# A change to a kernel

A Trainium2 kernel in Tile. Each change is traced through the code before it is run; then its result is given, and at the end why.

## The inputs

From the reference program:

~~~python
D_MODEL = 1024
BATCH = 1
SEQ = 512
DEPTH = 2
CTX_LEN = 256
GRID_W = 64
A_WIDTH = 512
A_GROUPS = 4
CHUNK = 128
B_HEADS = 8
B_QK_DIM = 64
B_V_DIM = 2 * B_QK_DIM
B_WIDTH = B_HEADS * B_V_DIM
QK_COLS = 2 * B_HEADS * B_QK_DIM
Q_BLOCK = 128
ROPE_THETA = 10000.0
C_WIDTH = 512
CONV_W = 3
N_BRANCH = 3
D_FF = 2816
EPS = 1e-6
A_U = 0
A_V = A_U + A_WIDTH
B_Q = A_V + A_WIDTH
B_K = B_Q + QK_COLS
B_V = B_K + QK_COLS
C_IN = B_V + B_WIDTH
GATE = C_IN + 3 * C_WIDTH
IN_COLS = GATE + N_BRANCH * D_MODEL
kernel_name = 'hybrid_sgu_diffattn_shortconv_dit'
_drawn_inputs = setup_inputs
def setup_inputs(seed: int = 0) -> dict:
    key = jax.random.key(seed)
    ks = jax.random.split(key, 32)
    D = D_MODEL
    def nrm(k, shape, scale):
        return jax.random.normal(k, shape, jnp.float32) * scale
    return {
        'x': nrm(ks[0], (BATCH, SEQ, D), 1.0),
        'c': nrm(ks[1], (BATCH, D), 1.0),
        'ctx': nrm(ks[2], (BATCH, CTX_LEN, D), 1.0),
        'c_ctx': nrm(ks[3], (D,), 1.0),
        'ada_w': nrm(ks[4], (DEPTH, D, 6 * D), 0.5 * D ** -0.5),
        'ada_b': nrm(ks[5], (DEPTH, 6 * D), 0.02),
        'norm1_g': 1.0 + nrm(ks[6], (DEPTH, D), 0.02),
        'norm2_g': 1.0 + nrm(ks[7], (DEPTH, D), 0.02),
        'w_in': nrm(ks[8], (DEPTH, D, IN_COLS), D ** -0.5),
        'sgu_ln_g': 1.0 + nrm(ks[9], (DEPTH, A_WIDTH), 0.02),
        'sgu_w': nrm(ks[10], (DEPTH, A_GROUPS, CHUNK, CHUNK), CHUNK ** -0.5),
        'sgu_b': 1.0 + nrm(ks[11], (DEPTH, A_GROUPS, CHUNK), 0.02),
        'q_norm_g': 1.0 + nrm(ks[12], (DEPTH, B_QK_DIM), 0.02),
        'k_norm_g': 1.0 + nrm(ks[13], (DEPTH, B_QK_DIM), 0.02),
        'lam_q1': nrm(ks[14], (DEPTH, B_QK_DIM), 0.1),
        'lam_k1': nrm(ks[15], (DEPTH, B_QK_DIM), 0.1),
        'lam_q2': nrm(ks[16], (DEPTH, B_QK_DIM), 0.1),
        'lam_k2': nrm(ks[17], (DEPTH, B_QK_DIM), 0.1),
        'subln_g': 1.0 + nrm(ks[18], (DEPTH, B_V_DIM), 0.02),
        'conv_w': nrm(ks[19], (DEPTH, CONV_W, C_WIDTH), CONV_W ** -0.5),
        'w_br_a': nrm(ks[20], (DEPTH, A_WIDTH, D), A_WIDTH ** -0.5),
        'w_br_b': nrm(ks[21], (DEPTH, B_WIDTH, D), B_WIDTH ** -0.5),
        'w_br_c': nrm(ks[22], (DEPTH, C_WIDTH, D), C_WIDTH ** -0.5),
        'w_out': nrm(ks[23], (DEPTH, D, D), D ** -0.5),
        'ffn_up': nrm(ks[24], (DEPTH, D, 2 * D_FF), D ** -0.5),
        'ffn_conv_w': nrm(ks[25], (DEPTH, CONV_W, 2 * D_FF), CONV_W ** -0.5),
        'ffn_conv_b': nrm(ks[26], (DEPTH, 2 * D_FF), 0.02),
        'ffn_down': nrm(ks[27], (DEPTH, D_FF, D), D_FF ** -0.5),
    }
def setup_inputs(seed=0):
    import zlib
    import numpy as np
    out = dict(_drawn_inputs(seed))
    spreads = {}
    factors = {'norm1_g': 4.613,
     'norm2_g': 17.838,
     'sgu_ln_g': 50.845,
     'sgu_b': 50.054,
     'q_norm_g': 32.15,
     'k_norm_g': 27.687,
     'lam_q1': 3.558,
     'lam_k1': 11.266,
     'lam_q2': 3.613,
     'lam_k2': 4.852,
     'subln_g': 200.0,
     'ffn_conv_b': 21.031}
    for name, (base, spread) in spreads.items():
        noise = np.random.default_rng([zlib.crc32(name.encode()), seed]).standard_normal(out[name].shape)
        drawn = base * np.exp(spread * noise) if base else spread * noise
        out[name] = __import__('jax').numpy.asarray(drawn.astype(out[name].dtype))
    for name, factor in factors.items():
        out[name] = (out[name] * factor).astype(out[name].dtype)
    return out
~~~

## The kernel

This version passes the check below. Parts that the changes do not touch are left out, as marked.

~~~python
import math
import numpy as np
import concourse.bass as bass
import concourse.tile as tile
from concourse import mybir
from concourse.masks import make_identity
F32 = mybir.dt.float32
F32R = mybir.dt.float32r
I32 = mybir.dt.int32
AF = mybir.ActivationFunctionType
ALU = mybir.AluOpType
AX = mybir.AxisListType
PSUM = bass.MemoryType.PSUM
DRAM = bass.MemoryType.DRAM
NL, NC, T, D = 512, 256, 768, 1024
NH, QD, VD = 8, 64, 128
FF = 2816
NFT = FF // 128
EPS = 1e-6
GROUPS = [(0, 8), (8, 16), (16, 22)]
C_U, C_VS, C_Q, C_K, C_V, C_C, C_G = 0, 512, 1024, 2048, 3072, 4096, 5632
PC_ADAB, PC_N1, PC_N2, PC_CW, PC_FW, PC_FB, PC_SUB, PC_LNG = 0, 48, 56, 64, 76, 208, 252, 253
PC_N = 257
RW_QG, RW_KG, RW_QS, RW_KS, RW_LAM, RW_N = 0, 64, 128, 192, 256, 512
N_HALF = 2 * (NH * 3 + 12 + 4 + 4 + 24 + 8 + 8 + 8 + 44 + 24)
N_ADA = 2 * 12 * 4
def weave(*gens):
    act = [[g, 0.0, float(tot)] for g, tot in gens]
    while act:
        act.sort(key=lambda e: e[1] / e[2])
        e = act[0]
        try:
            e[1] += next(e[0])
        except StopIteration:
            act.remove(e)
class Stream:
    def __init__(self, nc, dram, pool, rbufs, sbufs):
        self.nc, self.dram, self.pool = nc, dram, pool
        self.rbufs, self.sbufs = rbufs, sbufs
        self.keys, self.loaded, self.split = [], 0, 0
        self.raw, self.hl = {}, {}
    def load_to(self, n):
        n = min(n, N_HALF)
        while self.loaded < n:
            i = self.loaded
            t = self.pool.tile([128, 1024], F32, tag="wraw", bufs=self.rbufs, name="wraw")
            self.nc.sync.dma_start(t, self.dram[i])
            self.raw[i] = t
            self.loaded += 1
    def split_to(self, n):
        n = min(n, N_HALF)
        while self.split < n:
# ... lines 53 to 55 left out
            hi = self.pool.tile([128, 1024], F32R, tag="whi", bufs=self.sbufs, name="whi")
            lo = self.pool.tile([128, 1024], F32R, tag="wlo", bufs=self.sbufs, name="wlo")
# ... lines 58 to 60 left out
            self.split += 1
    def take(self, *key):
        i = len(self.keys)
        self.keys.append(key)
        self.split_to(i + 2)
        self.load_to(i + 2 + self.rbufs)
        return self.hl.pop(i)
class Raw:
    def __init__(self, nc, dram, pool, bufs):
        self.nc, self.dram, self.pool, self.bufs = nc, dram, pool, bufs
        self.keys, self.loaded, self.raw = [], 0, {}
    def load_to(self, n):
        while self.loaded < min(n, N_ADA):
            i = self.loaded
            t = self.pool.tile([128, 1024], F32, tag="araw", bufs=self.bufs, name="araw")
            self.nc.sync.dma_start(t, self.dram[i])
            self.raw[i] = t
            self.loaded += 1
    def take(self, *key):
        i = len(self.keys)
        self.keys.append(key)
        self.load_to(i + 1)
        return self.raw.pop(i)
class Net:
    def __init__(self, tc, d, out):
        self.tc, self.nc, self.d, self.out = tc, tc.nc, d, out
    def rsqrt(self, pool, v, n, tag):
        nc = self.nc
        y = pool.tile([128, n], F32, tag=tag + "y", bufs=1, name="rsy")
        t = pool.tile([128, n], F32, tag=tag + "t", bufs=1, name="rst")
        nv = pool.tile([128, n], F32, tag=tag + "n", bufs=1, name="rsn")
        nc.vector.tensor_scalar(y.bitcast(I32), v.bitcast(I32), 1, None, ALU.logical_shift_right)
        nc.vector.tensor_scalar(y.bitcast(I32), y.bitcast(I32), -1, 0x5F3759DF, ALU.mult, ALU.add)
        nc.vector.tensor_scalar(nv, v, -0.5, None, ALU.mult)
        for _ in range(3):
            nc.vector.tensor_tensor(t, y, y, ALU.mult)
            nc.vector.tensor_tensor(t, t, nv, ALU.mult)
            nc.vector.scalar_tensor_tensor(y, t, 1.5, y, ALU.add, ALU.mult)
        return y
    def split(self, hi, lo, x):
        self.nc.scalar.copy(hi, x)
        self.nc.vector.tensor_tensor(lo, x, hi.bitcast(F32), ALU.subtract)
    def gemm(self, w, ks, xs, segs, pss, c0=0, first=True, last=True):
        nc = self.nc
        hi, lo = w
        n = len(ks)
        for i, k in enumerate(ks):
            hh = hi[:, (c0 + k) * 128:(c0 + k + 1) * 128]
            hl = lo[:, (c0 + k) * 128:(c0 + k + 1) * 128]
            xh, xl = xs[k]
            st, sp = first and i == 0, last and i == n - 1
            for (o, m, _), ps in zip(segs, pss):
                nc.tensor.matmul(ps[:, :m], lhsT=hh, rhs=xh[:, o:o + m], start=st, stop=False)
                nc.tensor.matmul(ps[:, :m], lhsT=hh, rhs=xl[:, o:o + m], start=False, stop=False)
            for (o, m, _), ps in zip(segs, pss):
                nc.tensor.matmul(ps[:, :m], lhsT=hl, rhs=xh[:, o:o + m], start=False, stop=sp)
    def fm(self, key, ks=None, xs=None, segs=None, w=None, c0=0):
        segs = segs or self.segs
        w = w or self.ws.take(*key)
        pss = [self.mm.tile([128, 512], F32, tag="mm", name="mm") for _ in segs]
        self.gemm(w, ks or list(range(8)), xs or self.h, segs, pss, c0)
        return pss
    def ada_chunk(self, l, n):
        nc = self.nc
        ps = self.mm.tile([128, 512], F32, tag="mm", name="mm")
# ... lines 126 to 135 left out
        rows = self.small.tile([2, 512], F32, tag="adarow", bufs=1, name="adarow")
        nc.scalar.copy(rows, ps[0:2, :])
        pt = self.mm.tile([128, 512], F32, tag="mm", name="mm")
# ... lines 139 to 145 left out
    def ada_chunks(self, lst):
        for l, n in lst:
            yield from self.ada_chunk(l, n)
    def scales(self, l, which):
        nc = self.nc
        g = self.pc[l][:, (PC_N1, PC_N2)[which]:(PC_N1, PC_N2)[which] + 8]
        b0 = 24 * which
        res = []
        for s in range(2):
            a = self.small.tile([128, 8], F32, tag=f"A{s}", bufs=2, name="acol")
            nc.vector.scalar_tensor_tensor(a, self.mod[l][s][:, b0 + 8:b0 + 16], 1.0, g, ALU.add, ALU.mult)
            res.append((a, self.mod[l][s][:, b0:b0 + 8]))
        return res
    def sq_acc(self, pool, k, x, n):
        nc = self.nc
        if k == 0:
            self.acc = pool.tile([128, T], F32, tag="nacc", bufs=1, name="nacc")
            nc.scalar.activation(self.acc[:, :n], x[:, :n], AF.Square)
        else:
            s = pool.tile([128, T], F32, tag="nsq", bufs=2, name="nsq")
            nc.scalar.activation(s[:, :n], x[:, :n], AF.Square)
            nc.vector.tensor_tensor(self.acc[:, :n], self.acc[:, :n], s[:, :n], ALU.add)
    def norm(self, pool, l, which, xt, segs):
# ... lines 169 to 171 left out
        v = self.small.tile([128, 6], F32, tag="nv", bufs=1, name="nv")
        for b0 in range(0, nb, 4):
            b1 = min(nb, b0 + 4)
            ps = self.mm.tile([128, 512], F32, tag="mm", name="mm")
# ... lines 176 to 184 left out
        for b0 in range(0, nb, 4):
            b1 = min(nb, b0 + 4)
            ps = self.mm.tile([128, 512], F32, tag="mm", name="mm")
# ... lines 188 to 192 left out
        for k in range(8):
            hh = self.slots.tile([128, T], F32R, tag=f"H{2 * k}", name="hh")
            hl = self.slots.tile([128, T], F32R, tag=f"H{2 * k + 1}", name="hl")
            t = pool.tile([128, T], F32, tag="nsq", bufs=2, name="nt")
# ... lines 197 to 203 left out
            for o, m, s in segs:
                a, b = sc[s]
                nc.vector.scalar_tensor_tensor(hl[:, o:o + m], t[:, o:o + m], b[:, k:k + 1],
                                               hh[:, o:o + m].bitcast(F32), ALU.add, ALU.subtract)
            self.h.append((hh, hl))
            yield 3000
    def attn_setup(self, l, pool):
        nc = self.nc
        rl = self.slots.tile([128, T], F32, tag="B7", name="rl")
        row = rl[:, 0:RW_N]
        nc.sync.dma_start(row, self.d["rows"][l:l + 1, :].to_broadcast([128, RW_N]))
        cs = self.slots.tile([128, T], F32, tag="B0", name="cs")[:, 0:512].rearrange("p (i b c) -> p i b c", i=2, b=4)
        nc.sync.dma_start(cs, self.d["rope"])
        self.cosg = pool.tile([128, 2, 8, 64], F32, tag="cosg", name="cosg")
        self.sing = pool.tile([128, 2, 8, 64], F32, tag="sing", name="sing")
        self.gqk = pool.tile([128, 2, 64], F32, tag="gqk", name="gqk")
        nc.vector.tensor_scalar(row[:, RW_QG:RW_QG + 64], row[:, RW_QG:RW_QG + 64], -0.125, None, ALU.mult)
        nc.vector.tensor_scalar(row[:, RW_QS:RW_QS + 64], row[:, RW_QS:RW_QS + 64], -0.125, None, ALU.mult)
        nc.vector.tensor_copy(self.gqk, row[:, 0:128].rearrange("p (q c) -> p q c", q=2))
        for i, (tab, r0) in enumerate(((self.cosg, RW_QG), (self.sing, RW_QS))):
            for q in range(2):
                for a in range(2):
                    nc.gpsimd.tensor_tensor(
                        tab[:, q].rearrange("p (b a) c -> p b a c", a=2)[:, :, a, :], cs[:, i],
                        row[:, r0 + 64 * q:r0 + 64 * q + 64].unsqueeze(1).to_broadcast([128, 4, 64]), ALU.mult)
        lt = rl[:, 512:640].rearrange("p (i c) -> p i c", i=2)
        lam = row[:, RW_LAM:RW_LAM + 256].rearrange("p (i s c) -> p i s c", i=2, s=2)
        nc.vector.tensor_tensor(lt, lam[:, :, 0, :], lam[:, :, 1, :], ALU.mult)
        ls = pool.tile([128, 2], F32, tag="ls", name="ls")
        nc.vector.tensor_reduce(ls, lt, AX.X, ALU.add)
        nc.scalar.activation(ls, ls, AF.Exp)
        self.neglam = self.small.tile([128, 1], F32, tag="neglam", bufs=2, name="neglam")
        lam_init = 0.8 - 0.6 * math.exp(-0.3 * l)
        nc.vector.tensor_scalar(self.neglam, ls[:, 1:2], ls[:, 0:1], -lam_init, ALU.subtract, ALU.add)
    def proj(self, l, h, pool, st):
        nc = self.nc
        wa = self.ws.take("qk", l, h, 0)
        wb = self.ws.take("qk", l, h, 1)
        zs = pool.tile([128, 2, 6, 128], F32, tag="zs", bufs=1, name="zs")
        ss = pool.tile([128, 3, 8], F32, tag="ss", bufs=1, name="ss")
        for b in range(6):
            ps = self.mm.tile([128, 512], F32, tag="mm", name="mm")
            for k in range(8):
# ... lines 247 to 249 left out
                sl = slice(b * 128, b * 128 + 128)
                nc.tensor.matmul(ps[:, :256], lhsT=hh[:, sl], rhs=hi[:, c:c + 256], start=(k == 0), stop=False)
                nc.tensor.matmul(ps[:, :256], lhsT=hh[:, sl], rhs=lo[:, c:c + 256], start=False, stop=False)
                nc.tensor.matmul(ps[:, :256], lhsT=hl[:, sl], rhs=hi[:, c:c + 256], start=False, stop=(k == 7))
                if k == 3:
                    yield 1300
            nc.scalar.copy(zs[:, :, b, :], ps[:, :256].rearrange("p (q c) -> p q c", q=2))
            if b % 2:
                c = b // 2
                sq = pool.tile([128, 2, 256], F32, tag="rt", bufs=2, name="sq")
                nc.scalar.activation(sq, zs[:, :, 2 * c:2 * c + 2, :].rearrange("p q b c -> p q (b c)"), AF.Square)
                nc.vector.tensor_reduce(ss[:, c, :], sq.rearrange("p q (s c) -> p (q s) c", c=64), AX.X, ALU.add)
            yield 1300
        ssf = ss.rearrange("p c s -> p (c s)")
        nc.vector.tensor_scalar(ssf, ssf, 1.0 / QD, EPS, ALU.mult, ALU.add)
        r = self.rsqrt(pool, ssf, 24, "qk")
        w = self.ws.take("v", l, h)
        zv = self.slots.tile([128, T], F32, tag="B0", name="zv")
        for o, m, _ in ((0, 512, 0), (512, 256, 1)):
            ps = self.mm.tile([128, 512], F32, tag="mm", name="mm")
            for q in range(4):
                self.gemm(w, [2 * q, 2 * q + 1], self.h, ((o, m, 0),), (ps,), first=(q == 0), last=(q == 3))
                if q < 3:
                    yield 2.6 * m
            nc.scalar.copy(zv[:, o:o + m], ps[:, :m])
            yield 2.6 * m
        vh = pool.tile([128, 6, 128], F32R, tag="vh", bufs=2, name="vh")
        vl = pool.tile([128, 6, 128], F32R, tag="vl", bufs=2, name="vl")
        qT = pool.tile([128, 2, 2, T], F32R, tag="qT", bufs=1, name="qT")
        kT = [self.slots.tile([128, T], F32R, tag=f"B{1 + a}", name="kT") for a in range(2)]
        for c in range(3):
            zn = zs[:, :, 2 * c:2 * c + 2, :].rearrange("p q b (a e) -> p q (b a) e", a=2)
            rr = r[:, 8 * c:8 * c + 8].rearrange("p (q s) -> p q s", q=2)
            nc.vector.tensor_tensor(zn, zn, rr.unsqueeze(3).to_broadcast([128, 2, 4, 64]), ALU.mult)
            y = pool.tile([128, 2, 4, 64], F32, tag="ry", bufs=1, name="ry")
            if c < 2:
                t2 = pool.tile([128, 2, 4, 64], F32, tag="rt", bufs=2, name="rt")
                cg, sg = self.cosg[:, :, 4 * c:4 * c + 4, :], self.sing[:, :, 4 * c:4 * c + 4, :]
                nc.vector.tensor_tensor(t2[:, :, :, 0:32], zn[:, :, :, 32:64], sg[:, :, :, 0:32], ALU.mult)
                nc.vector.tensor_tensor(t2[:, :, :, 32:64], zn[:, :, :, 0:32], sg[:, :, :, 32:64], ALU.mult)
                nc.vector.tensor_tensor(y, zn, cg, ALU.mult)
                nc.gpsimd.tensor_tensor(y, y, t2, ALU.add)
            else:
                nc.vector.tensor_tensor(y, zn, self.gqk.unsqueeze(2).to_broadcast([128, 2, 4, 64]), ALU.mult)
            qk = pool.tile([128, 2, 4, 192], F32R, tag="qks", bufs=1, name="qks")
            nc.scalar.copy(qk[:, 0].rearrange("p s (v e) -> p s v e", v=3)[:, :, 0::2, :],
                           y[:, 0].unsqueeze(2).to_broadcast([128, 4, 2, 64]))
            nc.scalar.copy(qk[:, 1, :, 0:64], y[:, 1])
            nc.vector.tensor_tensor(qk[:, :, :, 64:128], y, qk[:, :, :, 0:64].bitcast(F32), ALU.subtract)
            yield 100
            t0 = c * 256
            for v in range(3):
                if v < 2 and c == 2 and l == 1:
                    continue
                pt = self.tp.tile([128, 512], F32, tag="T", name="T")
                for a in range(2):
                    for b in range(2):
                        src = qk[:, 0, 2 * b + a, 64 * v:64 * v + 128] if v < 2 else qk[:, 1, 2 * b + a, 0:128]
                        nc.tensor.transpose(pt[:, (2 * a + b) * 128:(2 * a + b + 1) * 128], src.bitcast(F32), self.ident)
                if v < 2:
                    nc.scalar.copy(qT[:, v, :, t0:t0 + 256], pt.rearrange("p (a t) -> p a t", a=2))
                else:
                    for a in range(2):
                        nc.scalar.copy(kT[a][:, t0:t0 + 256], pt[:, 256 * a:256 * a + 256])
            yield 800
        for b0, nb in ((0, 4), (4, 2)):
            pt = self.tp.tile([128, 512], F32, tag="T", name="T")
            for b in range(nb):
                nc.tensor.transpose(pt[:, b * 128:(b + 1) * 128], zv[:, (b0 + b) * 128:(b0 + b + 1) * 128], self.ident)
            pv = pt[:, :nb * 128].rearrange("p (b e) -> p b e", b=nb)
            nc.scalar.copy(vh[:, b0:b0 + nb, :], pv)
            nc.vector.tensor_tensor(vl[:, b0:b0 + nb, :], pv, vh[:, b0:b0 + nb, :].bitcast(F32), ALU.subtract)
        st["q"], st["k"], st["vh"], st["vl"] = qT, kT, vh, vl
        yield 500
    def scores(self, st, t0, k0, nk):
        nc = self.nc
        mn = self.small.tile([128, 2], F32, tag="mn", bufs=2, name="mn")
        sm = self.small.tile([128, 2], F32, tag="sm", bufs=2, name="sm")
        p = []
        for a in range(2):
            s = self.sp.tile([128, 1024], F32, tag="S", name="S")
            for v in range(2):
                for o in range(0, nk, 512):
                    m = min(512, nk - o)
                    nc.tensor.matmul(s[:, o:o + m], lhsT=st["q"][:, v, a, t0:t0 + 128],
                                     rhs=st["k"][a][:, k0 + o:k0 + o + m], start=(v == 0), stop=(v == 1))
            nc.vector.tensor_reduce(mn[:, a:a + 1], s[:, :nk], AX.X, ALU.min)
            pa = self.slots.tile([128, T], F32, tag=f"B{3 + a + 2 * (st['n'] % 2)}", name="pa")
            nc.scalar.activation(pa[:, :nk], s[:, :nk], AF.Exp, bias=mn[:, a:a + 1], scale=-1.0,
                                 accum_out=sm[:, a:a + 1])
            p.append(pa)
        st["n"] += 1
        rc = self.small.tile([128, 2], F32, tag="rc", bufs=2, name="rc")
        nc.vector.reciprocal(rc, sm)
        c1 = self.small.tile([128, 1], F32, tag="c1", bufs=2, name="c1")
        nc.vector.tensor_tensor(c1, rc[:, 1:2], self.neglam, ALU.mult)
        nc.gpsimd.tensor_scalar(p[0][:, :nk], p[0][:, :nk], rc[:, 0:1], None, ALU.mult)
        nc.vector.scalar_tensor_tensor(p[1][:, :nk], p[1][:, :nk], c1, p[0][:, :nk], ALU.mult, ALU.add)
        return p[1]
    def to_at(self, st, a, nk, j, pool):
        nc = self.nc
        if j == 0:
            st["ah"] = pool.tile([128, 6, 256], F32R, tag="ah", bufs=1, name="ah")
            st["al"] = pool.tile([128, 6, 256], F32R, tag="al", bufs=1, name="al")
        for b0 in range(0, nk // 128, 4):
            nb = min(4, nk // 128 - b0)
            pt = self.tp.tile([128, 512], F32, tag="T", name="T")
# ... lines 357 to 363 left out
    def av(self, st, kt0, nkt, yb, t0):
        nc = self.nc
        po = self.tp.tile([128, 512], F32, tag="T", name="T")
        for i in range(nkt):
            vh, vl = st["vh"][:, kt0 + i, :], st["vl"][:, kt0 + i, :]
            nc.tensor.matmul(po[:, :256], lhsT=vh, rhs=st["ah"][:, i, :], start=(i == 0), stop=False)
            nc.tensor.matmul(po[:, :256], lhsT=vh, rhs=st["al"][:, i, :], start=False, stop=False)
            nc.tensor.matmul(po[:, :256], lhsT=vl, rhs=st["ah"][:, i, :], start=False, stop=(i == nkt - 1))
        nc.scalar.copy(yb[:, t0:t0 + 256], po[:, :256])
    def attn(self, l, h, pool, st):
        yb = self.slots.tile([128, T], F32, tag=f"A{h}", name="yb")
        self.yb[h] = yb
        st["n"] = 0
        todo = []
        seq = [(0, 0, T), (128, 0, T), (256, 0, T), (384, 0, T)]
        if l == 0:
            seq += [(512, 512, NC), (640, 512, NC)]
        def fin(i, a):
            t0, k0, nk = seq[i]
            self.to_at(st, a, nk, i % 2, pool)
            if i % 2:
                return True
            return False
        pend = None
        for i, (t0, k0, nk) in enumerate(seq):
            a = self.scores(st, t0, k0, nk)
            yield 3.4 * nk / 768 * 512
            if pend is not None:
                pi, pa = pend
                if fin(pi, pa):
                    yield 500
                    tt, kk, nn = seq[pi]
                    self.av(st, kk // 128, nn // 128, yb, tt - 128)
                    yield 2000 * nn / 768
                else:
                    yield 500
            pend = (i, a)
        pi, pa = pend
        fin(pi, pa)
        yield 500
        tt, kk, nn = seq[pi]
        self.av(st, kk // 128, nn // 128, yb, tt - 128)
        yield 2000
    def subln(self, l, pool):
        nc = self.nc
        segs = self.segs
        nb = sum(s[1] for s in segs) // 128
        n = nb * 128
        v = pool.tile([128, 8 * nb], F32, tag="sv", name="sv")
        for h in range(8):
            s = self.slots.tile([128, T], F32, tag="B7", name="ssq")
            nc.scalar.activation(s[:, :n], self.yb[h][:, :n], AF.Square)
            for b0 in range(0, nb, 4):
                b1 = min(nb, b0 + 4)
                ps = self.mm.tile([128, 512], F32, tag="mm", name="mm")
                for b in range(b0, b1):
                    nc.tensor.matmul(ps[:, (b - b0) * 128:(b - b0 + 1) * 128], lhsT=s[:, b * 128:(b + 1) * 128],
                                     rhs=self.ones, start=True, stop=True)
                nc.vector.tensor_scalar(v[:, h * nb + b0:h * nb + b1],
                                        ps.rearrange("p (b c) -> p b c", c=128)[:, 0:b1 - b0, 0],
                                        1.0 / VD, EPS, ALU.mult, ALU.add)
            yield 1300
        r = self.rsqrt(pool, v, 8 * nb, "sl")
        for h in range(8):
            for o, m, _ in segs:
                ps = self.mm.tile([128, 512], F32, tag="mm", name="mm")
                for b in range(m // 128):
                    i = h * nb + o // 128 + b
                    nc.tensor.matmul(ps[:, b * 128:(b + 1) * 128], lhsT=r[:, i:i + 1].to_broadcast([128, 128]),
                                     rhs=self.ident, start=True, stop=True)
                nc.vector.scalar_tensor_tensor(self.yb[h][:, o:o + m], self.yb[h][:, o:o + m], self.subg,
                                               ps[:, :m], ALU.mult, ALU.mult)
            yield 1300
    def conv(self, dst, src, w, bias, segs, srcs=None):
        nc = self.nc
        for i, (o, m, _) in enumerate(segs):
            s = src[:, o:o + m] if srcs is None else srcs[i][:, :m]
            if bias is None:
                nc.scalar.activation(dst[:, o:o + m], s, AF.Identity, scale=w[1])
            else:
                nc.scalar.activation(dst[:, o:o + m], s, AF.Identity, scale=w[1], bias=bias)
            nc.vector.scalar_tensor_tensor(dst[:, o + 1:o + m], s[:, :m - 1], w[0], dst[:, o + 1:o + m],
                                           ALU.mult, ALU.add)
            nc.vector.scalar_tensor_tensor(dst[:, o:o + m - 1], s[:, 1:], w[2], dst[:, o:o + m - 1],
                                           ALU.mult, ALU.add)
    def branch_c(self, l, pool):
        nc = self.nc
        segs = self.segs
        n = sum(s[1] for s in segs)
        pc = self.pc[l]
        self.yc = []
        for i in range(4):
            pg = self.fm(("c", l, 1, i))
            gc = self.slots.tile([128, T], F32, tag="B4", name="gc")
            for (o, m, _), ps in zip(segs, pg):
                nc.scalar.copy(gc[:, o:o + m], ps[:, :m])
            yield 7800
            px = self.fm(("c", l, 2, i))
            p = self.slots.tile([128, T], F32, tag="B5", name="cp")
            for (o, m, _), ps in zip(segs, px):
                nc.vector.tensor_tensor(p[:, o:o + m], gc[:, o:o + m], ps[:, :m], ALU.mult)
            c = self.slots.tile([128, T], F32, tag="B6", name="cc")
            self.conv(c, p, [pc[:, PC_CW + 4 * j + i:PC_CW + 4 * j + i + 1] for j in range(3)], None, segs)
            yield 7800
            pb = self.fm(("c", l, 0, i))
            for (o, m, _), ps in zip(segs, pb):
                nc.vector.tensor_tensor(c[:, o:o + m], c[:, o:o + m], ps[:, :m], ALU.mult)
            yh = pool.tile([128, T], F32R, tag="yk", name="yh")
            yl = pool.tile([128, T], F32R, tag="yk", name="yl")
            self.split(yh[:, :n], yl[:, :n], c[:, :n])
            self.yc.append((yh, yl))
            yield 7800
    def branch_a(self, l, pool):
        nc = self.nc
        segs = self.segs
        n = sum(s[1] for s in segs)
        nb = n // 128
        pc = self.pc[l]
        wst = pool.tile([128, 4, 128], F32, tag="wst", name="wst")
        nc.sync.dma_start(wst, self.d["wst"][l])
        bb = pool.tile([128, 4, 128], F32, tag="bb", name="bb")
        nc.sync.dma_start(bb, self.d["sgub"][l:l + 1].to_broadcast([128, 4, 128]))
        vg = []
        for i in range(4):
            pv = self.fm(("vs", l, i))
            v = self.slots.tile([128, T], F32, tag=f"B{i}", name="vg")
            for (o, m, _), ps in zip(segs, pv):
                nc.scalar.activation(v[:, o:o + m], ps[:, :m], AF.Gelu_apprx_tanh)
            vg.append(v)
            yield 7800
        vt = pool.tile([128, 6, 512], F32, tag="vt", name="vt")
        mv = pool.tile([128, 6, 2], F32, tag="mv", name="mv")
        self.ya = []
        us = {}
        def ugate(g):
            pu = self.fm(("u", l, g))
            u = self.slots.tile([128, T], F32, tag=("B4", "B5")[g % 2], name="ug")
            for (o, m, _), ps in zip(segs, pu):
                nc.scalar.activation(u[:, o:o + m], ps[:, :m], AF.Gelu_apprx_tanh)
            us[g] = u
        ugate(0)
        yield 7800
        for b in range(nb):
            pt = self.mm.tile([128, 512], F32, tag="mm", name="mm")
# ... lines 508 to 510 left out
            st6 = pool.tile([128, 6], F32, tag="st6", bufs=2, name="st6")
            nc.vector.bn_stats(st6, vt[:, b, :])
            nc.vector.bn_aggr(mv[:, b, :], st6)
        ve = pool.tile([128, nb], F32, tag="ve", name="ve")
# ... lines 515 to 520 left out
        for g in range(4):
            mx = self.slots.tile([128, T], F32, tag=("B6", "B7")[g % 2], name="mx")
            lng = pc[:, PC_LNG + g:PC_LNG + g + 1]
            for o, m, _ in segs:
                ps = self.mm.tile([128, 512], F32, tag="mm", name="mm")
# ... lines 526 to 533 left out
            yh = pool.tile([128, T], F32R, tag="yk", name="yh")
            yl = pool.tile([128, T], F32R, tag="yk", name="yl")
# ... lines 536 to 541 left out
    def gate(self, l, b, j, pool):
        nc = self.nc
        pg = self.fm(("g", l, b, j))
        s = pool.tile([128, T], F32, tag="t1", bufs=2, name="sg")
        for (o, m, _), ps in zip(self.segs, pg):
            nc.scalar.activation(s[:, o:o + m], ps[:, :m], AF.Sigmoid)
        return s
    def merge_ac(self, l, pool):
        nc = self.nc
        segs = self.segs
        n = sum(s[1] for s in segs)
        self.mp = []
        for j in range(8):
            sa = self.gate(l, 0, j, pool)
            yield 7800
            w = self.ws.take("wac", l, j)
            pa = self.fm(None, ks=[0, 1, 2, 3], xs=self.ya, w=w, c0=0)
            mp = self.slots.tile([128, T], F32, tag=f"B{j}", name="mp")
            for (o, m, _), ps in zip(segs, pa):
                nc.vector.tensor_tensor(mp[:, o:o + m], sa[:, o:o + m], ps[:, :m], ALU.mult)
            pcx = self.fm(None, ks=[0, 1, 2, 3], xs=self.yc, w=w, c0=4)
            yield 7800
            sc = self.gate(l, 2, j, pool)
            for (o, m, _), ps in zip(segs, pcx):
                nc.vector.tensor_tensor(sc[:, o:o + m], sc[:, o:o + m], ps[:, :m], ALU.mult)
            nc.gpsimd.tensor_tensor(mp[:, :n], mp[:, :n], sc[:, :n], ALU.add)
            self.mp.append(mp)
            yield 7800
    def merge_b(self, l, pool):
        nc = self.nc
        segs = self.segs
        n = sum(s[1] for s in segs)
        ybs = []
        for h in range(8):
            yh = pool.tile([128, T], F32R, tag="yk", name="ybh")
            yl = pool.tile([128, T], F32R, tag="yk", name="ybl")
# ... lines 578 to 580 left out
        for j in range(8):
# ... lines 582 to 587 left out
            mh = self.slots.tile([128, T], F32R, tag=f"A{j}", name="mh")
            ml = self.slots.tile([128, T], F32R, tag=f"B{j}", name="ml")
# ... lines 590 to 592 left out
    def residual(self, x, pss, g, j, segs):
        for (o, m, s), ps in zip(segs, pss):
            self.nc.vector.scalar_tensor_tensor(x[:, o:o + m], ps[:, :m], self.mod[self.l][s][:, g + j:g + j + 1],
                                                x[:, o:o + m], ALU.mult, ALU.add)
    def w_out(self, l, pool, tmp, xt):
        n = sum(s[1] for s in self.segs)
        for j in range(8):
            po = self.fm(("wo", l, j), xs=self.m)
            self.residual(xt[j], po, 16, j, self.segs)
            self.sq_acc(tmp, j, xt[j], n)
            yield 7800
    def ffn(self, l, pool, xt, after):
        nc = self.nc
        segs = self.segs
        n = sum(s[1] for s in segs)
        pc = self.pc[l]
        for gi, (j0, j1) in enumerate(GROUPS):
            act = []
            for j in range(j0, j1):
                cs = []
                for v in range(2):
                    pu = self.fm(("up", l, v, j))
                    c = pool.tile([128, T], F32, tag=f"c{v}", bufs=2, name="cv")
# ... lines 616 to 623 left out
                ah = self.slots.tile([128, T], F32R, tag=f"A{j - j0}", name="ah")
                al = self.slots.tile([128, T], F32R, tag=f"B{j - j0}", name="al")
# ... lines 626 to 633 left out
    def run(self):
        tc, nc, d = self.tc, self.nc, self.d
        S_FULL, S_LAT = ((0, 512, 0), (512, 256, 1)), ((0, 512, 0),)
        def psum_all():
            return tc.tile_pool(name="mm", bufs=8, space=PSUM)
        def run(g):
            for _ in g:
                pass
        with tc.tile_pool(name="const", bufs=1) as const, tc.tile_pool(name="w", bufs=1) as wp, \
                tc.tile_pool(name="slots", bufs=1) as slots, tc.tile_pool(name="scr", bufs=1, space=DRAM) as scr:
            self.slots, self.small = slots, const
            cc = const.tile([128, 8, 2], F32, name="cc")
            nc.sync.dma_start(cc, d["cc"])
            self.silu = const.tile([128, 8, 2], F32, name="silu")
            nc.scalar.activation(self.silu, cc, AF.Silu)
            self.ws = Stream(nc, d["w"], wp, 2, 3)
            self.ast = Raw(nc, d["ada"], wp, 2)
            self.ast.load_to(2)
            self.ident = const.tile([128, 128], F32, name="ident")
            make_identity(nc, self.ident)
            self.ones = const.tile([128, 128], F32, name="ones")
            nc.vector.memset(self.ones, 1.0)
            self.pc, self.mod = [], []
            for l in range(2):
                t = const.tile([128, PC_N], F32, name=f"pc{l}")
                nc.sync.dma_start(t, d["pcol"][l])
                self.pc.append(t)
                self.mod.append([const.tile([128, 48], F32, name=f"mod{l}{s}") for s in range(2)])
            xscr = scr.tile([8, 128, NL], F32, name="xscr")
            self.yb = [None] * 8
            xpool = tc.tile_pool(name="x0", bufs=1)
            xp = xpool.__enter__()
            xt = []
            mmp = psum_all()
            self.mm = mmp.__enter__()
            for k in range(8):
                t = xp.tile([128, T], F32, tag=f"x{k}", name="x")
                nc.sync.dma_start(t, d["xT"][k])
                xt.append(t)
            for k in range(8):
                self.sq_acc(xp, k, xt[k], T)
            run(self.ada_chunks([(0, n) for n in range(4)]))
            ada_att = {0: [(0, n) for n in (4, 5, 6, 7, 8, 9)], 1: [(1, n) for n in (4, 5, 6, 7, 8, 9)]}
            ada_n2 = {0: [(0, 10), (0, 11), (1, 0), (1, 1), (1, 2), (1, 3)], 1: [(1, 10), (1, 11)]}
            for l in range(2):
                self.l = l
                self.segs = S_FULL
                run(self.norm(xp, l, 0, xt, S_FULL))
                mmp.__exit__(None, None, None)
                xpool.__exit__(None, None, None)
                self.segs = S_FULL if l == 0 else S_LAT
                with tc.tile_pool(name="attn", bufs=1) as ap, tc.tile_pool(name="pmm", bufs=2, space=PSUM) as self.mm, \
                        tc.tile_pool(name="ps", bufs=2, space=PSUM) as self.sp, \
                        tc.tile_pool(name="pt", bufs=2, space=PSUM) as self.tp:
                    self.attn_setup(l, ap)
                    st = [dict() for _ in range(8)]
                    run(self.proj(l, 0, ap, st[0]))
                    ada = list(ada_att[l])
                    for h in range(8):
                        gens = [(self.attn(l, h, ap, st[h]), 16000)]
                        if h < 7:
                            gens.append((self.proj(l, h + 1, ap, st[h + 1]), 26500))
                        if ada and h >= 1:
                            gens.append((self.ada_chunks([ada.pop(0)]), 7300))
                        weave(*gens)
                    run(self.ada_chunks(ada))
                mmp = psum_all()
                self.mm = mmp.__enter__()
                lam_init = 0.8 - 0.6 * math.exp(-0.3 * l)
                self.subg = const.tile([128, 1], F32, tag="subg", bufs=1, name="subg")
                nc.vector.tensor_scalar(self.subg, self.pc[l][:, PC_SUB:PC_SUB + 1], 1.0 - lam_init, None, ALU.mult)
                with tc.tile_pool(name="yk", bufs=16) as yk:
                    class PP:
                        def __init__(self, tmp):
                            self.tmp = tmp
                        def tile(self, shape, dt, tag=None, bufs=None, name=None):
                            if tag == "yk":
                                return yk.tile(shape, dt, tag=tag, name=name)
                            return self.tmp.tile(shape, dt, tag=tag, bufs=bufs or 1, name=name)
                    with tc.tile_pool(name="tmpa", bufs=1) as tmp:
                        pp = PP(tmp)
                        weave((self.branch_c(l, pp), 93600), (self.subln(l, pp), 20800))
                        run(self.branch_a(l, pp))
                    with tc.tile_pool(name="tmpb", bufs=1) as tmp:
                        pp = PP(tmp)
                        run(self.merge_ac(l, pp))
                        run(self.merge_b(l, pp))
                xpool = tc.tile_pool(name=f"x{l + 1}", bufs=1)
                xp = xpool.__enter__()
                xt = []
                n = sum(s[1] for s in self.segs)
                for k in range(8):
                    t = xp.tile([128, T], F32, tag=f"x{k}", name="x")
                    nc.sync.dma_start(t[:, :n], d["xT"][k] if l == 0 else xscr[k])
                    xt.append(t)
                run(self.w_out(l, xp, xp, xt))
                weave((self.norm(xp, l, 1, xt, self.segs), 26000), (self.ada_chunks(ada_n2[l]), 41000))
                with tc.tile_pool(name="ff", bufs=1) as fp:
                    def after(mt):
                        if l == 0:
                            nc.sync.dma_start(xscr[mt], xt[mt][:, :NL])
                            self.sq_acc(xp, mt, xt[mt], T)
                        else:
                            nc.sync.dma_start(self.out[mt], xt[mt][:, :NL])
                    run(self.ffn(l, fp, xt, after))
            mmp.__exit__(None, None, None)
            xpool.__exit__(None, None, None)
        assert len(self.ws.keys) == N_HALF and len(self.ast.keys) == N_ADA, (len(self.ws.keys), len(self.ast.keys))
def build(nc, shapes):
    d = {n: nc.dram_tensor(n, s, F32, kind="ExternalInput").ap() for n, s in shapes.items()}
    out = nc.dram_tensor("outT", (8, 128, NL), F32, kind="ExternalOutput").ap()
    with tile.TileContext(nc) as tc:
        net = Net(tc, d, out)
        with tc.manual_schedule():
            net.run()
    return net
SHAPES = {
# ... lines 751 to 753 left out
def d_perm():
    return np.array([a * 32 + s * 16 + f for s in range(2) for a in range(2) for f in range(16)])
# ... lines 756 to 765 left out
def ktile(a):
    k, n = a.shape[0] // 128, a.shape[1]
    return a.reshape(k, 128, n).transpose(1, 0, 2).reshape(128, k * n)
# ... lines 769 to 804 left out
def cols(a):
    return a.reshape(-1, 128).T
# ... lines 807 to 833 left out
def kernel(**inputs):
    import concourse.bacc as bacc
    from concourse.bass_utils import run_bass_kernel_spmd
    x = {n: np.asarray(a) for n, a in inputs.items()}
    nc = bacc.Bacc("TRN2", target_bir_lowering=False, num_devices=1)
    net = build(nc, SHAPES)
    r = run_bass_kernel_spmd(nc, [layout(x, net)], core_ids=[0])
    o = r.results[0]["outT"]
    return np.ascontiguousarray(o.reshape(D, NL).T).reshape(1, NL, D)
~~~

## The check

Each version is built for the chip and then run in the instruction-level simulator with its race detector on. The run must end, and the outputs must be finite and agree with the reference within bounds. A version can fail by a data race, a semaphore race, a deadlock, NaN or inf, wrong values, a read of memory that it has not written, or a refusal by the build. The simulator fills memory that was never written with NaN and refuses most reads of bytes that still belong to an earlier tile. Tile gives a tile its slot at its first write; tiles of one tag take their slots in the order in which the code first writes them, while other ready work may be reordered; a deadlock over slots is found when the kernel is built.

## Change 1, to the kernel above

~~~diff
--- before.py
+++ after.py
@@ -235,7 +235,7 @@
         self.neglam = self.small.tile([128, 1], F32, tag="neglam", bufs=2, name="neglam")
         lam_init = 0.8 - 0.6 * math.exp(-0.3 * l)
         nc.vector.tensor_scalar(self.neglam, ls[:, 1:2], ls[:, 0:1], -lam_init, ALU.subtract, ALU.add)
-    def proj(self, l, h, pool, st):
+    def qk_proj(self, l, h, pool, st):
         nc = self.nc
         wa = self.ws.take("qk", l, h, 0)
         wb = self.ws.take("qk", l, h, 1)
@@ -260,9 +260,60 @@
                 nc.scalar.activation(sq, zs[:, :, 2 * c:2 * c + 2, :].rearrange("p q b c -> p q (b c)"), AF.Square)
                 nc.vector.tensor_reduce(ss[:, c, :], sq.rearrange("p q (s c) -> p (q s) c", c=64), AX.X, ALU.add)
             yield 1300
-        ssf = ss.rearrange("p c s -> p (c s)")
+        st["zs"], st["ss"] = zs, ss
+    def qk_norm(self, l, h, pool, st):
+        nc = self.nc
+        ssf = st["ss"].rearrange("p c s -> p (c s)")
         nc.vector.tensor_scalar(ssf, ssf, 1.0 / QD, EPS, ALU.mult, ALU.add)
-        r = self.rsqrt(pool, ssf, 24, "qk")
+        st["r"] = self.rsqrt(pool, ssf, 24, "qk")
+    def qk_rope(self, l, c, pool, st):
+        nc = self.nc
+        zn = st["zs"][:, :, 2 * c:2 * c + 2, :].rearrange("p q b (a e) -> p q (b a) e", a=2)
+        rr = st["r"][:, 8 * c:8 * c + 8].rearrange("p (q s) -> p q s", q=2)
+        nc.vector.tensor_tensor(zn, zn, rr.unsqueeze(3).to_broadcast([128, 2, 4, 64]), ALU.mult)
+        y = pool.tile([128, 2, 4, 64], F32, tag="ry", bufs=1, name="ry")
+        if c < 2:
+            t2 = pool.tile([128, 2, 4, 64], F32, tag="rt", bufs=2, name="rt")
+            cg, sg = self.cosg[:, :, 4 * c:4 * c + 4, :], self.sing[:, :, 4 * c:4 * c + 4, :]
+            nc.vector.tensor_tensor(t2[:, :, :, 0:32], zn[:, :, :, 32:64], sg[:, :, :, 0:32], ALU.mult)
+            nc.vector.tensor_tensor(t2[:, :, :, 32:64], zn[:, :, :, 0:32], sg[:, :, :, 32:64], ALU.mult)
+            nc.vector.tensor_tensor(y, zn, cg, ALU.mult)
+            nc.vector.tensor_tensor(y, y, t2, ALU.add)
+        else:
+            nc.vector.tensor_tensor(y, zn, self.gqk.unsqueeze(2).to_broadcast([128, 2, 4, 64]), ALU.mult)
+        qs = pool.tile([128, 4, 192], F32R, tag="qs", bufs=1, name="qs")
+        ks = pool.tile([128, 4, 128], F32R, tag="ks", bufs=1, name="ks")
+        nc.scalar.copy(qs.rearrange("p s (v e) -> p s v e", v=3)[:, :, 0::2, :],
+                       y[:, 0].unsqueeze(2).to_broadcast([128, 4, 2, 64]))
+        nc.scalar.copy(ks[:, :, 0:64], y[:, 1])
+        nc.vector.tensor_tensor(qs[:, :, 64:128], y[:, 0], qs[:, :, 0:64].bitcast(F32), ALU.subtract)
+        nc.vector.tensor_tensor(ks[:, :, 64:128], y[:, 1], ks[:, :, 0:64].bitcast(F32), ALU.subtract)
+        return qs, ks
+    def qk_tr(self, l, h, pool, st):
+        nc = self.nc
+        qT = pool.tile([128, 2, 2, T], F32R, tag="qT", bufs=1, name="qT")
+        kT = [self.slots.tile([128, T], F32R, tag=f"B{1 + a}", name="kT") for a in range(2)]
+        for c in range(3):
+            qs, ks = self.qk_rope(l, c, pool, st)
+            yield 10
+            t0 = c * 256
+            for v in range(3):
+                if v < 2 and c == 2 and l == 1:
+                    continue
+                pt = self.tp.tile([128, 512], F32, tag="T", name="T")
+                for a in range(2):
+                    for b in range(2):
+                        src = qs[:, 2 * b + a, 64 * v:64 * v + 128] if v < 2 else ks[:, 2 * b + a, :]
+                        nc.tensor.transpose(pt[:, (2 * a + b) * 128:(2 * a + b + 1) * 128], src.bitcast(F32), self.ident)
+                if v < 2:
+                    nc.scalar.copy(qT[:, v, :, t0:t0 + 256], pt.rearrange("p (a t) -> p a t", a=2))
+                else:
+                    for a in range(2):
+                        nc.scalar.copy(kT[a][:, t0:t0 + 256], pt[:, 256 * a:256 * a + 256])
+                yield 430
+        st["q"], st["k"] = qT, kT
+    def v_proj(self, l, h, pool, st):
+        nc = self.nc
         w = self.ws.take("v", l, h)
         zv = self.slots.tile([128, T], F32, tag="B0", name="zv")
         for o, m, _ in ((0, 512, 0), (512, 256, 1)):
@@ -273,45 +324,13 @@
                     yield 2.6 * m
             nc.scalar.copy(zv[:, o:o + m], ps[:, :m])
             yield 2.6 * m
+        st["zv"] = zv
+    def v_tr(self, l, h, pool, st):
+        nc = self.nc
+        zv = st["zv"]
         vh = pool.tile([128, 6, 128], F32R, tag="vh", bufs=2, name="vh")
         vl = pool.tile([128, 6, 128], F32R, tag="vl", bufs=2, name="vl")
-        qT = pool.tile([128, 2, 2, T], F32R, tag="qT", bufs=1, name="qT")
-        kT = [self.slots.tile([128, T], F32R, tag=f"B{1 + a}", name="kT") for a in range(2)]
-        for c in range(3):
-            zn = zs[:, :, 2 * c:2 * c + 2, :].rearrange("p q b (a e) -> p q (b a) e", a=2)
-            rr = r[:, 8 * c:8 * c + 8].rearrange("p (q s) -> p q s", q=2)
-            nc.vector.tensor_tensor(zn, zn, rr.unsqueeze(3).to_broadcast([128, 2, 4, 64]), ALU.mult)
-            y = pool.tile([128, 2, 4, 64], F32, tag="ry", bufs=1, name="ry")
-            if c < 2:
-                t2 = pool.tile([128, 2, 4, 64], F32, tag="rt", bufs=2, name="rt")
-                cg, sg = self.cosg[:, :, 4 * c:4 * c + 4, :], self.sing[:, :, 4 * c:4 * c + 4, :]
-                nc.vector.tensor_tensor(t2[:, :, :, 0:32], zn[:, :, :, 32:64], sg[:, :, :, 0:32], ALU.mult)
-                nc.vector.tensor_tensor(t2[:, :, :, 32:64], zn[:, :, :, 0:32], sg[:, :, :, 32:64], ALU.mult)
-                nc.vector.tensor_tensor(y, zn, cg, ALU.mult)
-                nc.gpsimd.tensor_tensor(y, y, t2, ALU.add)
-            else:
-                nc.vector.tensor_tensor(y, zn, self.gqk.unsqueeze(2).to_broadcast([128, 2, 4, 64]), ALU.mult)
-            qk = pool.tile([128, 2, 4, 192], F32R, tag="qks", bufs=1, name="qks")
-            nc.scalar.copy(qk[:, 0].rearrange("p s (v e) -> p s v e", v=3)[:, :, 0::2, :],
-                           y[:, 0].unsqueeze(2).to_broadcast([128, 4, 2, 64]))
-            nc.scalar.copy(qk[:, 1, :, 0:64], y[:, 1])
-            nc.vector.tensor_tensor(qk[:, :, :, 64:128], y, qk[:, :, :, 0:64].bitcast(F32), ALU.subtract)
-            yield 100
-            t0 = c * 256
-            for v in range(3):
-                if v < 2 and c == 2 and l == 1:
-                    continue
-                pt = self.tp.tile([128, 512], F32, tag="T", name="T")
-                for a in range(2):
-                    for b in range(2):
-                        src = qk[:, 0, 2 * b + a, 64 * v:64 * v + 128] if v < 2 else qk[:, 1, 2 * b + a, 0:128]
-                        nc.tensor.transpose(pt[:, (2 * a + b) * 128:(2 * a + b + 1) * 128], src.bitcast(F32), self.ident)
-                if v < 2:
-                    nc.scalar.copy(qT[:, v, :, t0:t0 + 256], pt.rearrange("p (a t) -> p a t", a=2))
-                else:
-                    for a in range(2):
-                        nc.scalar.copy(kT[a][:, t0:t0 + 256], pt[:, 256 * a:256 * a + 256])
-            yield 800
+        st["vh"], st["vl"] = vh, vl
         for b0, nb in ((0, 4), (4, 2)):
             pt = self.tp.tile([128, 512], F32, tag="T", name="T")
             for b in range(nb):
@@ -319,8 +338,31 @@
             pv = pt[:, :nb * 128].rearrange("p (b e) -> p b e", b=nb)
             nc.scalar.copy(vh[:, b0:b0 + nb, :], pv)
             nc.vector.tensor_tensor(vl[:, b0:b0 + nb, :], pv, vh[:, b0:b0 + nb, :].bitcast(F32), ALU.subtract)
-        st["q"], st["k"], st["vh"], st["vl"] = qT, kT, vh, vl
-        yield 500
+            yield 430
+    def c_fill(self, l, pool, scr):
+        nc = self.nc
+        segs = self.segs
+        n = sum(s[1] for s in segs)
+        pc = self.pc[l]
+        def half(b, i, evac):
+            w = self.ws.take("c", l, b, i)
+            for o, m, _ in segs:
+                ps = self.mm.tile([128, 512], F32, tag="mm", name="mm")
+                for q in range(4):
+                    self.gemm(w, [2 * q, 2 * q + 1], self.h, ((o, m, 0),), (ps,), first=(q == 0), last=(q == 3))
+                    if q == 3:
+                        evac(o, m, ps)
+                    yield 2.6 * m
+        for i in range(4):
+            p = self.slots.tile([128, T], F32, tag="B7", name="cp")
+            c = pool.tile([128, T], F32, tag="cc", bufs=1, name="cc")
+            yield from half(1, i, lambda o, m, ps: nc.scalar.copy(p[:, o:o + m], ps[:, :m]))
+            yield from half(2, i, lambda o, m, ps: nc.vector.tensor_tensor(
+                p[:, o:o + m], p[:, o:o + m], ps[:, :m], ALU.mult))
+            self.conv(c, p, [pc[:, PC_CW + 4 * j + i:PC_CW + 4 * j + i + 1] for j in range(3)], None, segs)
+            yield from half(0, i, lambda o, m, ps: nc.vector.tensor_tensor(
+                c[:, o:o + m], c[:, o:o + m], ps[:, :m], ALU.mult))
+            nc.sync.dma_start(scr[i][:, :n], c[:, :n])
     def scores(self, st, t0, k0, nk):
         nc = self.nc
         mn = self.small.tile([128, 2], F32, tag="mn", bufs=2, name="mn")
@@ -446,33 +488,17 @@
                                            ALU.mult, ALU.add)
             nc.vector.scalar_tensor_tensor(dst[:, o:o + m - 1], s[:, 1:], w[2], dst[:, o:o + m - 1],
                                            ALU.mult, ALU.add)
-    def branch_c(self, l, pool):
-        nc = self.nc
-        segs = self.segs
-        n = sum(s[1] for s in segs)
-        pc = self.pc[l]
+    def load_c(self, l, pool, scr):
+        n = sum(s[1] for s in self.segs)
         self.yc = []
         for i in range(4):
-            pg = self.fm(("c", l, 1, i))
-            gc = self.slots.tile([128, T], F32, tag="B4", name="gc")
-            for (o, m, _), ps in zip(segs, pg):
-                nc.scalar.copy(gc[:, o:o + m], ps[:, :m])
-            yield 7800
-            px = self.fm(("c", l, 2, i))
-            p = self.slots.tile([128, T], F32, tag="B5", name="cp")
-            for (o, m, _), ps in zip(segs, px):
-                nc.vector.tensor_tensor(p[:, o:o + m], gc[:, o:o + m], ps[:, :m], ALU.mult)
-            c = self.slots.tile([128, T], F32, tag="B6", name="cc")
-            self.conv(c, p, [pc[:, PC_CW + 4 * j + i:PC_CW + 4 * j + i + 1] for j in range(3)], None, segs)
-            yield 7800
-            pb = self.fm(("c", l, 0, i))
-            for (o, m, _), ps in zip(segs, pb):
-                nc.vector.tensor_tensor(c[:, o:o + m], c[:, o:o + m], ps[:, :m], ALU.mult)
+            c = self.slots.tile([128, T], F32, tag=f"B{4 + i}", name="cl")
+            self.nc.sync.dma_start(c[:, :n], scr[i][:, :n])
             yh = pool.tile([128, T], F32R, tag="yk", name="yh")
             yl = pool.tile([128, T], F32R, tag="yk", name="yl")
             self.split(yh[:, :n], yl[:, :n], c[:, :n])
             self.yc.append((yh, yl))
-            yield 7800
+            yield 1000
     def branch_a(self, l, pool):
         nc = self.nc
         segs = self.segs
@@ -660,6 +686,7 @@
                 self.pc.append(t)
                 self.mod.append([const.tile([128, 48], F32, name=f"mod{l}{s}") for s in range(2)])
             xscr = scr.tile([8, 128, NL], F32, name="xscr")
+            cscr = scr.tile([4, 128, T], F32, name="cscr")
             self.yb = [None] * 8
             xpool = tc.tile_pool(name="x0", bufs=1)
             xp = xpool.__enter__()
@@ -687,15 +714,38 @@
                         tc.tile_pool(name="pt", bufs=2, space=PSUM) as self.tp:
                     self.attn_setup(l, ap)
                     st = [dict() for _ in range(8)]
-                    run(self.proj(l, 0, ap, st[0]))
+                    cgen = self.c_fill(l, ap, cscr)
                     ada = list(ada_att[l])
+                    def pull(ns):
+                        for c in cgen:
+                            ns -= c
+                            if ns <= 0:
+                                return
+                    def fill(ns):
+                        for c in cgen:
+                            yield c
+                            ns -= c
+                            if ns <= 0:
+                                return
+                    ctot = 94000 if l == 0 else 62400
+                    def prep(h, amount):
+                        self.qk_norm(l, h, ap, st[h])
+                        run(self.v_proj(l, h, ap, st[h]))
+                        weave((self.qk_tr(l, h, ap, st[h]), 4000), (fill(amount), amount))
+                        run(self.v_tr(l, h, ap, st[h]))
+                    run(self.qk_proj(l, 0, ap, st[0]))
+                    prep(0, ctot * 0.15)
                     for h in range(8):
                         gens = [(self.attn(l, h, ap, st[h]), 16000)]
                         if h < 7:
-                            gens.append((self.proj(l, h + 1, ap, st[h + 1]), 26500))
+                            gens.append((self.qk_proj(l, h + 1, ap, st[h + 1]), 15700))
+                        else:
+                            gens.append((fill(1e9), ctot * 0.3))
                         if ada and h >= 1:
                             gens.append((self.ada_chunks([ada.pop(0)]), 7300))
                         weave(*gens)
+                        if h < 7:
+                            prep(h + 1, ctot * 0.08)
                     run(self.ada_chunks(ada))
                 mmp = psum_all()
                 self.mm = mmp.__enter__()
@@ -712,8 +762,8 @@
                             return self.tmp.tile(shape, dt, tag=tag, bufs=bufs or 1, name=name)
                     with tc.tile_pool(name="tmpa", bufs=1) as tmp:
                         pp = PP(tmp)
-                        weave((self.branch_c(l, pp), 93600), (self.subln(l, pp), 20800))
-                        run(self.branch_a(l, pp))
+                        run(self.load_c(l, pp, cscr))
+                        weave((self.branch_a(l, pp), 62000), (self.subln(l, pp), 40000))
                     with tc.tile_pool(name="tmpb", bufs=1) as tmp:
                         pp = PP(tmp)
                         run(self.merge_ac(l, pp))
~~~

### Trace

1. Hunks in order.
 - `proj` becomes `qk_proj`, which stores `st["zs"]`, `st["ss"]`.
 - New `qk_norm`, `qk_rope` (tags `ry`, `rt`, new `qs` and `ks` replacing `qks`; the final add moves from gpsimd to vector) and `qk_tr` (`qT`, slots B1/B2, PSUM tag `T`).
 - `v_proj` (B0, PSUM tag `mm`) and `v_tr` (`vh`, `vl`, `T`) become separate.
 - New `c_fill`: weights from `ws`, PSUM `mm`, slot B7, new tag `cc`, DMA to DRAM `scr[i]`.
 - `branch_c` becomes `load_c` (B4..B7, `yk`).
 - `run` adds `cscr`, a shared generator `cgen`, and `fill`, `pull`, `prep`; it weaves `branch_a` with `subln`.

2. Rope. `qs` is [128,4,192]: the copy fills 0:64 and 128:192, the subtract fills 64:128. For v=0 the source is 0:64 and 64:128, for v=1 it is 64:192. `ks` is [128,4,128], filled as 0:64 and 64:128, then read whole. These are the old values. The vector add takes two SBUF inputs starting at partition 0, which is legal. In layer 1 at c=2, `qs` is written and no transpose reads it. The columns of `qT` from 512 stay unwritten, and layer 1's `seq` reads queries only up to 512. The values hold.

3. Names and lifetimes. `zs`, `ss` and `r` have one buffer each. `qk_proj(h+1)` writes `zs` after `prep(h)` finished `qk_tr(h)`. `qT`, B1 and B2 for h+1 are written in `prep(h+1)`, after the weave that holds `attn(h)` has ended. `zv` in B0 is consumed by `v_tr` before the next `v_proj`. These agree with the order of the code.

4. Arithmetic of `c_fill`. `half(1)` copies into p, `half(2)` multiplies p by the PSUM result, `conv` writes all of c over each segment, `half(0)` multiplies c. The lambdas run within their own trip of i. This is gc*px, the convolution, then times pb, as before. `scr[i][:, :n]` is written for n=768 or 512, and `load_c` reads the same n from the same DRAM tile, whose dependencies Tile tracks. `fill(1e9)` at h=7 drains `cgen`, so all four blocks are written.

5. Could `subln` and `branch_a`, now woven, collide on B7? `subln` uses B7 during its first 8 trips, 10400 of its weight 40000, ratio 0.26. `branch_a` reaches the `mx` loop only after 6*7800 = 46800 of 62000, ratio 0.75. `subln` ends at 20800/40000 = 0.52. Its B7 tiles come first. `load_c`'s B7 tile is read at once by `split`. No overlap.

6. SBUF in the attention phase, bytes per partition.
 - Slots: 32*3072 = 98304.
 - Weights: 2*4096 + 6*4096 + 2*4096 = 40960.
 - Attention pool: tables 8192, gqk 512, ls 32, zs 6144, ss 96, rt 4096, vh and vl 12288, qT 12288, ry 2048, qs 3072, ks 2048, cc 3072, ah and al 12288, rsqrt 288; sum 66464.
 - Printed const tiles, small ones rounded to 32: about 6600.
 - Sum about 212330 against about 212,800.
 
 The previous sum was 2048 less. About 500 bytes remain, and `ada_chunk` and `norm` have unprinted lines that may hold small tiles. On the printed lines it fits, narrowly.

7. Where does the first `fill` stop? `amount` is 94000*0.15 = 14100. A half yields 4*1331.2 + 4*665.6 = 7987.2. After the first half: 7987.2. After segment 0 of the second: 13312.0. Then 13977.6, then 14643.2, where `ns <= 0`. So `cgen` is suspended in `half(2, 0)`, segment 1, after q=1. Its matmuls for q=2 and q=3 still have to read the weight, and its `mm` tile is an open accumulation.

8. What does that suspended weight cost the stream? Takes so far: 0 wa, 1 wb, 2 v, 3 c(1,0), 4 c(2,0). The stream has `sbufs` = 3. `take` calls `split_to(i + 2)`, so take 4 wrote tile 5. The next code is `weave(attn(0), qk_proj(1))`:
 - take 5 (wa) splits tile 6: live 4, 5, 6, with 3 finished.
 - take 6 (wb) splits tile 7: its `whi`/`wlo` need a slot, but 4, 5 and 6 are all unfinished.
 
 Tile 4's last readers come in `prep(1)`, after `v_proj(1)`; tiles 5 and 6 are read by `qk_proj(1)`'s matmuls, written after this split.

9. Did the old code ever need a fourth? There, wa=i, wb=i+1 and the prefetched i+2 fill exactly three, and `take("v")` asks for i+3 only after the `qk` matmuls. It never exceeded three in code order. The new code does at its first h=0 weave.

10. Can reordering rescue it? Tile 7's write waits for the release of 4, 5 or 6. Their remaining matmuls need `mm` banks and scalar copies but not tile 7, so a scheduler free to move those ahead of the split would find no true cycle. But the program is traced under `with tc.manual_schedule()`, and `weave` with costs in nanoseconds only makes sense if the written order is kept. In written order the split on ScalarE and VectorE stands before the `zs` copies that free `mm`. ScalarE and VectorE queues are strict FIFO, as the Trainium skill's PSUM page says, so the split blocks the copies, the matmuls stop for banks, and tiles 5 and 6 are never released. The behaviour of `manual_schedule` itself is not printed.

11. PSUM `mm` has bufs=2 in this phase. The suspended half holds one bank throughout the weave if it stops within an accumulation. `qk_proj` holds the other across `if k == 3: yield 1300`. From h=1 `ada_chunk` also asks for `mm`; its yields are unprinted, but interleaved inside that open accumulation it would want a third. This is a second shortage of the same kind, met later.

12. Weighing. The arithmetic, renamed state, DRAM round trip and B7 use close. Space is narrow but fits on printed lines. The earliest fault is the fourth live weight at take 6, in layer 0 before head 1: in code order it blocks on every run, and Tile would find it while building. It falls away only if the scheduler may hoist the `qk` work over the blocked split. The forecast is a deadlock over slots.

Verdict before the run: it deadlocks (chance of passing: 29 in 100).

### Result

The version deadlocked.

~~~text
DeadlockException: Deadlock detected!
Tile whi_899 (needed by I-901, InstTensorCopy from kernel.py::58) is waiting for a slot of tag 'whi' (without tag= or offset=, a tile's tag is its name) of pool 'w' (bufs=3); all of that tag's slots are held by whi_672, whi_781, whi_893.
Tile wraw_903 (needed by I-904, InstDMACopy from kernel.py::47) is waiting for a slot of tag 'wraw' (without tag= or offset=, a tile's tag is its name) of pool 'w' (bufs=2); all of that tag's slots are held by wraw_785, wraw_897.
Tile mm_957 (needed by I-958, InstMatmult from kernel.py::251) is waiting for a slot of tag 'mm' (without tag= or offset=, a tile's tag is its name) of pool 'pmm' (bufs=2); all of that tag's slots are held by mm_841, mm_907.
If the tiles on a line above must be live at the same time, raise bufs= for their tag or give some of them another tag.
  line 889, in kernel: net = build(nc, SHAPES)
  line 795, in build: with tile.TileContext(nc) as tc:
~~~

## Trying a fix

Steps 7 and 8 found it: `whi_899` is take 6's split. `whi_672` is the suspended `half(2, 0)` weight, `whi_781` and `whi_893` are takes 5 and 6. `mm_957` shows step 11's shortage. The repair must suspend `cgen` only between halves; a fourth buffer costs 8192 bytes.

~~~diff
--- before.py
+++ after.py
@@ -353,4 +353,5 @@
                     if q == 3:
                         evac(o, m, ps)
+                    self.chold = q < 3 or o + m < n
                     yield 2.6 * m
         for i in range(4):
@@ -720,5 +721,5 @@
                         for c in cgen:
                             ns -= c
-                            if ns <= 0:
+                            if ns <= 0 and not self.chold:
                                 return
                     def fill(ns):
@@ -726,5 +727,5 @@
                             yield c
                             ns -= c
-                            if ns <= 0:
+                            if ns <= 0 and not self.chold:
                                 return
                     ctot = 94000 if l == 0 else 62400
~~~

Every `fill` now ends with its weight read and its `mm` tile evacuated, so the next head finds three `whi` slots and two banks, as the old code did. Both layers fill two halves in `prep(0)`, one in each of seven later preps, and three at h=7, where no other code takes weights or `mm`. B7 and `cc` stay held, but nothing else there asks for them. The main risk is the narrow SBUF total, some 500 bytes, with lines left out. Chance of passing: 85 in 100.

The patched version passed the check.

The pass confirms the cause: each `fill` now stops after a whole half, though nothing was run on a chip. The patch cures the fault for the check and keeps the change's order, giving up only stops inside a half. `pull` is never called, so its line is untested. Correction to "`mm_957` shows step 11's shortage": it is `qk_proj`'s matmul, and `ada_chunk` joins only from h=1. Finishing the half after `prep`'s `weave` should also serve, but that was not run.

## Why change 1 failed

The deciding rule is from the code and the message: a slot is freed only after its tile's last reader, and here that reader is written behind the request, under `tc.manual_schedule()`, which keeps the written order. Before the change `fm` issued every matmul of a `c` weight between two yields, and `proj` finished its `qk` matmuls before it took the `v` weight. No weight stayed half read while another generator took from the stream.

On a chip. The build stops while the instructions are being ordered, so no program exists and nothing reaches a chip.

The trace in hindsight. Steps 7 and 8 decided it: recounted, 7987.2, 13312.0, 13977.6 and 14643.2 are right, and the fourth weight is asked for at take 6. Step 10 guessed at `manual_schedule` and took the split's engines from left-out lines; the result settles that no reordering rescued the build. Step 6 left its total open to small unprinted tiles; the patched version keeps the same buffers and passes, so the space doubt closes. Step 11's bank held across the weave is likely the message's `mm_841`. Its collision with `ada_chunk` was not run, rests partly on left-out lines, and the patched version no longer holds that bank.

To carry over. When a generator that takes tiles from a shared prefetching stream is suspended by a cost budget, find the exact yield where it stops. Count the tiles still to be read there, plus those the next consumer takes and prefetches, against `bufs`.
